# A change to a kernel

A Trainium2 kernel in raw Bass. Each change is traced through the code before it is run; then its result is given, and at the end why.

## The inputs

From the reference program:

~~~python
D_MODEL = 1024
BATCH = 1
SEQ = 512
DEPTH = 2
DEC_BATCH = 8
DEC_SEQ = 8
PAST_LEN = 4096
PAGE_SIZE = 128
CONV_WIDTH = 512
CONV_K = 3
RET_HEADS = 4
RET_DK = 128
RET_DV = 256
RET_QK_WIDTH = RET_HEADS * RET_DK
RET_V_WIDTH = RET_HEADS * RET_DV
RET_CHUNK = 128
MEM_LEN = 256
MEM_HEADS = 4
MEM_HEAD_DIM = 128
MEM_WIDTH = MEM_HEADS * MEM_HEAD_DIM
N_BRANCH = 3
D_FF = 4 * D_MODEL
ROPE_BASE = 10000.0
LN_EPS = 1e-5
GN_EPS = 1e-6
DEEPNORM_ALPHA = (2 * DEPTH) ** 0.25
DEEPNORM_BETA = (8 * DEPTH) ** -0.25
SPLITS = (CONV_WIDTH, CONV_WIDTH, CONV_WIDTH, RET_QK_WIDTH, RET_QK_WIDTH,
          RET_V_WIDTH, RET_V_WIDTH, MEM_WIDTH, N_BRANCH * D_MODEL)
IN_WIDTH = sum(SPLITS)
kernel_name = "hybrid_conv_retention_memory_deepnorm_step"
_drawn_inputs = setup_inputs
def setup_inputs(seed: int = 0) -> dict:
    key = jax.random.key(seed)
    ks = jax.random.split(key, 24)
    f32 = jnp.float32
    nrm = lambda k, shape, scale: jax.random.normal(k, shape, f32) * scale
    return {
        "x_prompt": nrm(ks[0], (BATCH, SEQ, D_MODEL), 1.0),
        "x_sample": nrm(ks[1], (DEC_BATCH, DEC_SEQ, D_MODEL), 1.0),
        "cache_mem_k": nrm(ks[2], (DEPTH, DEC_BATCH, MEM_LEN, MEM_HEADS, MEM_HEAD_DIM), 1.0),
        "cache_mem_v": nrm(ks[3], (DEPTH, DEC_BATCH, MEM_LEN, MEM_HEADS, MEM_HEAD_DIM), 1.0),
        "state_conv": nrm(ks[4], (DEPTH, DEC_BATCH, CONV_K - 1, CONV_WIDTH), 1.0),
        "state_ret": nrm(ks[5], (DEPTH, DEC_BATCH, RET_HEADS, RET_DK, RET_DV), RET_DK ** -0.5),
        "mem_prompt": nrm(ks[6], (BATCH, MEM_LEN, D_MODEL), 1.0),
        "w_in": nrm(ks[7], (DEPTH, D_MODEL, IN_WIDTH), D_MODEL ** -0.5),
        "b_gate": nrm(ks[8], (DEPTH, N_BRANCH * D_MODEL), 0.02),
        "conv_w": nrm(ks[9], (DEPTH, CONV_K, CONV_WIDTH), CONV_K ** -0.5),
        "ret_gn_g": 1.0 + nrm(ks[10], (DEPTH, RET_V_WIDTH), 0.02),
        "w_conv_out": nrm(ks[11], (DEPTH, CONV_WIDTH, D_MODEL), CONV_WIDTH ** -0.5),
        "w_ret_out": nrm(ks[12], (DEPTH, RET_V_WIDTH, D_MODEL), RET_V_WIDTH ** -0.5),
        "w_mem_out": nrm(ks[13], (DEPTH, MEM_WIDTH, D_MODEL), MEM_WIDTH ** -0.5),
        "w_out": nrm(ks[14], (DEPTH, D_MODEL, D_MODEL), DEEPNORM_BETA * D_MODEL ** -0.5),
        "w_mem_kv": nrm(ks[15], (DEPTH, D_MODEL, 2 * MEM_WIDTH), D_MODEL ** -0.5),
        "ln1_g": 1.0 + nrm(ks[16], (DEPTH, D_MODEL), 0.02),
        "ln1_b": nrm(ks[17], (DEPTH, D_MODEL), 0.02),
        "w_up": nrm(ks[18], (DEPTH, D_MODEL, D_FF), D_MODEL ** -0.5),
        "w_down": nrm(ks[19], (DEPTH, D_FF, D_MODEL), DEEPNORM_BETA * D_FF ** -0.5),
        "ln2_g": 1.0 + nrm(ks[20], (DEPTH, D_MODEL), 0.02),
        "ln2_b": nrm(ks[21], (DEPTH, D_MODEL), 0.02),
    }
def setup_inputs(seed=0):
    import zlib
    import numpy as np
    out = dict(_drawn_inputs(seed))
    spreads = {}
    factors = {'b_gate': 8.0, 'ret_gn_g': 8.0}
    for name, (base, spread) in spreads.items():
        noise = np.random.default_rng([zlib.crc32(name.encode()), seed]).standard_normal(out[name].shape)
        drawn = base * np.exp(spread * noise) if base else spread * noise
        out[name] = __import__('jax').numpy.asarray(drawn.astype(out[name].dtype))
    for name, factor in factors.items():
        out[name] = (out[name] * factor).astype(out[name].dtype)
    return out
~~~

## The kernel

This version passes the check below. Parts that the changes do not touch are left out, as marked.

~~~python
import numpy as np
import concourse.bass as bass
from concourse import mybir
F32 = mybir.dt.float32
F32R = mybir.dt.float32r
ALU = mybir.AluOpType
ACT = mybir.ActivationFunctionType
AX = mybir.AxisListType
DEPTH = 2
D = 1024
SEQ, NB, TS = 512, 8, 8
NS = NB * TS
N = NS + SEQ
HALF = N // 2
P = 128
KT = D // P
CW, H, DK, DV, ML = 512, 4, 128, 256, 256
CHUNK = 128
NCH = SEQ // CHUNK
ALPHA = (2 * DEPTH) ** 0.25
LN_EPS, GN_EPS = 1e-5, 1e-6
ATT_SCALE = P ** -0.5
RET_SCALE = DK ** -0.5
LOG_G = [float(np.log1p(-np.exp2(-5.0 - h))) for h in range(H)]
G_CHUNK = [float(np.exp(CHUNK * g)) for g in LOG_G]
G_TS = [float(np.exp(TS * g)) for g in LOG_G]
PAD = NB * (TS + 2) + SEQ + 2
C_CB, C_CC, C_CH, C_RQ, C_MQ, C_GATE = 0, 512, 1024, 1536, 4608, 5120
T_RQK, T_RV, T_RG, T_RO, T_KV, T_MQ, T_CC, T_CH, T_CB = 0, 8, 16, 24, 40, 48, 52, 56, 60
T_AM, T_WO, T_FF, TILES = 64, 96, 104, 168
STATE_RING = 5
KV_RING = 5
SHIFT_TILES = 3
RING = 4
PIECE = KT * P
K_COS = 0
K_SIN = K_COS + N
K_DMP = K_SIN + N
K_DMS = K_DMP + H * P
K_QDP = K_DMS + H * NS
K_QDS = K_QDP + H * P
K_KDP = K_QDS + H * NS
K_KDS = K_KDP + H
K_ID = K_KDS + H * NB
K_MEAN = K_ID + P
K_ALL = K_MEAN + P
V_BG, V_GN, V_CONV, V_LG1, V_LB1, V_LG2, V_LB2 = 0, 24, 32, 44, 52, 60, 68
V_ALL = 76
SIDE = [[], [], [], []]
# ... lines 50 to 70 left out
def use(l, bank, tag):
    return l * len(SIDE[bank]) + SIDE[bank].index(tag) + 1
def layers(nc, xT, memT, kT_cache, v_cache, conv_state, ret_state, w_in, w_conv_out, w_ret_out,
# ... lines 74 to 76 left out
    def place(name, shape, dt, offset=None):
        size = 4 * int(np.prod(shape[1:]))
        if offset is None:
            offset, at[0] = at[0], at[0] + (size + 31) // 32 * 32
        return nc.alloc_sbuf_tensor_at(name, shape, dt, offset=offset)
    def here():
        return at[0]
# ... lines 84 to 86 left out
    x_hi = place("x_hi", [P, KT, N], F32R)
    x_lo = place("x_lo", [P, KT, N], F32R)
# ... lines 89 to 101 left out
    S = place("S", [P, H, DV], F32, a_r + 8192)
# ... lines 103 to 111 left out
    def c_at(name, shape, dt, first):
        return place(name, shape, dt, a_c + 4 * first)
# ... lines 114 to 137 left out
    shift = c_at("shift", [P, N], F32, 9728)
    racc, dacc, sqacc, var, inv = (place(n, [P, N], F32, a_g + 4 * N * i)
                                   for i, n in enumerate(("racc", "dacc", "sqacc", "var", "inv")))
    sq = place("sq", [P, 2, N], F32, a_g + 20 * N)
# ... lines 142 to 158 left out
    per_d = table_sb[:, K_MEAN:K_MEAN + P]
    def const3(first, a, b, p=P):
        return table_sb[0:p, first:first + a * b].rearrange("p (a b) -> p a b", a=a)
    def vcol(i):
        return vec[:, i:i + 1]
    def s_in(b):
        b %= STATE_RING
        return s_in_c[:, b, :, :] if b < 2 else s_in_g[:, :, :] if b == 2 else s_in_v[:, b - 3, :, :]
    def kv_slot(i):
        i %= KV_RING
        return kv_c[:, i, :] if i < 2 else kv_z[:, i - 2, :] if i < 4 else kv_g[:, :]
    gp = nc.alloc_psum_tensor("gp", [P, 4, 512], F32)
    qb = nc.alloc_psum_tensor("qb", [P, 4, 512], F32)
    def pair(par):
        return gp[:, 2 * par:2 * par + 2, 0:HALF]
    def halves(ap):
        return ap.rearrange("p (a b) -> p a b", a=2)
    sem = nc.alloc_semaphore
    split_done = sem("split_done")
    tile_done = sem("tile_done")
    pair_free = [sem(f"pair_free{i}") for i in range(2)]
    stage_full = [sem(f"stage_full{i}") for i in range(RING)]
    hi_done = sem("hi_done")
    split_begun = sem("split_begun")
    side_full = [sem(f"side_full{i}") for i in range(4)]
    side_free = [sem(f"side_free{i}") for i in range(4)]
    dve_step = sem("dve_step")
    act_step = sem("act_step")
    table_in, x_in, vec_in, hist_in, mem_in = (sem(n) for n in ("table_in", "x_in", "vec_in", "hist_in", "mem_in"))
    s_in_full = [sem(f"s_in_full{i}") for i in range(STATE_RING)]
    s_out_done = [sem(f"s_out_done{i}") for i in range(STATE_RING)]
    values_done = sem("values_done")
    oT_ready = sem("oT_ready")
    kv_full = [sem(f"kv_full{i}") for i in range(KV_RING)]
    kv_used = sem("kv_used")
# ... lines 194 to 213 left out
    sum_ready = sem("sum_ready")
    shift_in = sem("shift_in")
    d_ready = sem("d_ready")
    sq_ready = sem("sq_ready")
    sq_added = sem("sq_added")
# ... lines 219 to 222 left out
    y1_ready = sem("y1_ready")
    xh_in = sem("xh_in")
    r_ready = sem("r_ready")
    relu_in = sem("relu_in")
    hid_ready = sem("hid_ready")
    km_out, st_out, tail_out, y_out = sem("km_out"), sem("st_out"), sem("tail_out"), sem("y_out")
    def filled(eng, l, bank, tag):
        eng.wait_ge(side_full[bank], use(l, bank, tag))
    def drained(eng, l, bank, tag):
        eng.wait_ge(side_free[bank], use(l, bank, tag) + 1)
    def tile_is_done(eng, l, t):
        eng.wait_ge(tile_done, l * TILES + t + 1 + RING)
# ... lines 235 to 237 left out
    def _(sp):
        def load(l, t, slot, src):
            sp.wait_ge(split_done, l * TILES + t + 1)
            rows = src.shape[0] * src.shape[1] // P
            sp.dma_start(stage[:, slot, 0:rows * P].rearrange("p (k c) -> p k c", k=rows),
                         src.rearrange("l (k p) c -> p (l k) c", p=P)).then_inc(stage_full[slot], 16)
        def four(l, t, w, col, rows=slice(0, D)):
            for i in range(4):
                load(l, t + i, i, w[bass.ds(l, 1), rows, bass.ds(col + i * P, P)])
        with sp.Fori(0, DEPTH) as l:
            with sp.Fori(0, 6) as j:
                four(l, j * 4 + T_RQK, w_in, j * 512 + C_RQ)
            with sp.Fori(0, 2) as j:
                four(l, j * 8 + T_RO, w_in, j * 512 + C_GATE + D)
                four(l, j * 8 + T_RO + 4, w_ret_out, j * 512)
            with sp.Fori(0, 2) as j:
                four(l, j * 4 + T_KV, w_mem_kv, j * 512)
            four(l, T_MQ, w_in, C_MQ)
            four(l, T_CC, w_in, C_CC)
            with sp.Fori(0, 2) as j:
                four(l, j * 4 + T_CH, w_in, j * (C_CB - C_CH) + C_CH)
            for br, w in ((0, w_conv_out), (1, w_mem_out)):
                with sp.Fori(0, 2) as j:
                    four(l, j * 8 + T_AM + 16 * br, w_in, j * 512 + C_GATE + 2 * D * br)
                    four(l, j * 8 + T_AM + 16 * br + 4, w, j * 512, slice(0, CW))
            with sp.Fori(0, 2) as j:
                four(l, j * 4 + T_WO, w_out, j * 512)
            with sp.Fori(0, 4) as g:
                with sp.Fori(0, 2) as j:
                    four(l, g * 16 + j * 4 + T_FF, w_up, g * D + j * 512)
                with sp.Fori(0, 2) as j:
                    four(l, g * 16 + j * 4 + T_FF + 8, w_down, j * 512, bass.ds(g * D, D))
        sp.wait_ge(r_ready, DEPTH * 16)
        sp.dma_start(yT.rearrange("(k p) n -> p k n", p=P), r[:, :, :]).then_inc(y_out, 16)
        sp.wait_ge(y_out, 16)
        sp.wait_ge(km_out, 32 * DEPTH)
        sp.wait_ge(st_out, 16 * DEPTH)
        sp.wait_ge(tail_out, 16 * DEPTH)
        for i in range(STATE_RING):
            sp.wait_ge(s_out_done[i], 16 * state_loads(i) * DEPTH)
    @block.gpsimd
    def _(pool):
        pool.sem_inc(split_done, RING)
        def split_four(l, first):
            n = l * TILES + first
            for s in range(RING):
                pool.wait_ge(tile_done, n + s + 1)
                pool.wait_ge(stage_full[s], l * (TILES * 4) + first * 4 + 16)
                pool.sem_inc(split_begun, 1)
                nc.gpsimd.tensor_scalar(w_hi[:, s, :], stage[:, s, :], 1.0, 1.0, ALU.mult, ALU.mult).then_inc(hi_done, 1)
                pool.wait_ge(hi_done, n + s + 1)
                nc.gpsimd.tensor_tensor(w_lo[:, s, :], stage[:, s, :], w_hi[:, s, :].bitcast(F32),
                                        ALU.subtract).then_inc(split_done, 1)
        def centre(l, x):
            pool.wait_ge(rest_in, l * 4 + 2 * x + 1)
            for k in range(2, KT):
                nc.gpsimd.tensor_tensor(r[:, k, :], r[:, k, :], racc[:, :], ALU.subtract).then_inc(centred_p, 1)
        with pool.Fori(0, DEPTH) as l:
            with pool.Fori(0, T_FF // RING) as it:
                split_four(l, it * RING)
            centre(l, 0)
            with pool.Fori(0, (TILES - T_FF) // RING) as it:
                split_four(l, it * RING + T_FF)
            centre(l, 1)
    @block.tensor
    def _(pe):
        mm = nc.tensor.matmul
        pe.sem_inc(tile_done, RING)
        def product(l, t, half_t, i, hi, lo, nk=KT, wait_k=None):
            pe.wait_ge(split_done, l * TILES + t + 1 + RING)
            pe.wait_ge(pair_free[i % 2], l * (TILES // 2) + half_t + 1)
            n, last = 0, None
            for k in range(nk):
                if wait_k is not None:
                    wait_k(k)
                for w, x in ((w_hi, hi), (w_hi, lo), (w_lo, hi)):
                    for half in range(2):
                        last = mm(gp[:, 2 * (i % 2) + half, 0:HALF], w[:, i % 4, k * P:(k + 1) * P],
                                  x(k, half), start=(n == 0), stop=(n == 3 * nk - 1))
                    n += 1
            last.then_inc(tile_done, 1)
        def tiles_of(buf, first=None):
            def get(k, half):
                if first is None:
                    return buf[:, k, half * HALF:(half + 1) * HALF]
                return buf[:, bass.ds(first + k, 1), half * HALF:(half + 1) * HALF].rearrange("p a b -> p (a b)")
            return get
        X = (tiles_of(x_hi), tiles_of(x_lo))
        B = (tiles_of(b_hi), tiles_of(b_lo))
        M = (tiles_of(m_hi), tiles_of(m_lo))
        def take(l, bank, tag):
            pe.wait_ge(side_free[bank], use(l, bank, tag))
        def f32(out, lhsT, rhs, start=True, stop=True, shared=False):
            return mm(out, lhsT, rhs, start=start, stop=stop, **({"skip_group_check": True} if shared else {}))
        def transpose(out, in_, p=P):
            return nc.tensor.transpose(out, in_, ident[0:p, 0:p])
        def flip(out, in_, p=P):
            return f32(out, in_, ident[0:p, 0:p])
        pe.wait_ge(table_in, 16)
        with pe.Fori(0, DEPTH) as l:
            for i in range(8):
                product(l, T_RQK + i, (T_RQK + i) // 2, i, *X,
                        wait_k=(lambda k: pe.wait_ge(x_ready, l * 16 + k + 1)) if i == 0 else None)
            with pe.Fori(0, 2) as j:
                for i in (0, 2):
# ... lines 343 to 355 left out
                                n += 1
                        if t == 4:
                            last.then_inc(values_done, 1)
                    last.then_inc(tile_done, 2)
            def swish(i):
                product(l, T_RG + i, (T_RG + i) // 2, i, *X)
            pe.wait_ge(rot_done, l * 8 + 8 + 2)
            pe.wait_ge(v_ready, l * 8 + 8)
            for c in range(NCH):
                cols = slice(NS + c * P, NS + (c + 1) * P)
                take(l, 0, ("sc", c))
                for h in range(H):
                    last = f32(qb[:, 0, h * P:(h + 1) * P], kT[:, h, cols], qT[:, h, cols])
                last.then_inc(side_full[0], 1)
                take(l, 1, ("kt", c))
                for h in range(H):
                    last = transpose(qb[:, 1, h * P:(h + 1) * P], kT[:, h, cols])
                last.then_inc(side_full[1], 1)
                swish(2 * c)
                drained(pe, l, 0, ("sc", c))
                for bank in (2, 3):
                    take(l, bank, ("o", c))
                    for h in (2 * bank - 4, 2 * bank - 3):
                        out = qb[:, bank, (h % 2) * DV:(h % 2 + 1) * DV]
                        last = f32(out, sc[:, h, :], v[:, c + 1, h * DV:(h + 1) * DV], stop=(c == 0))
                        if c > 0:
                            last = f32(out, qd[:, h, :], S[:, h, :], start=False)
                    last.then_inc(side_full[bank], 1)
                drained(pe, l, 1, ("kt", c))
                for bank in (0, 1):
# ... lines 386 to 397 left out
            def sample_out(h):
                return qb[0:NS, 2 + h // 2, (h % 2) * DV:(h % 2 + 1) * DV]
            def ret_gate(i):
                product(l, T_RO + i, (T_RO + i) // 2, i, *X)
# ... lines 402 to 476 left out
            Z = (tiles_of(b_hi, 0), tiles_of(b_lo, 0))
            Y = (tiles_of(b_hi, 4), tiles_of(b_lo, 4))
            def conv(*tiles):
                for n in tiles:
                    product(l, T_AM + n, (T_AM + n) // 2, n, *(Z if n // 4 % 2 else X), nk=4 if n // 4 % 2 else KT)
            pe.wait_ge(mq_ready, l * 4 + 4)
            pe.wait_ge(km_ready, l * 8 + 8)
            def qk(h):
                b0 = 2 * (h % 2)
                for bank in (0, 1):
                    take(l, b0 + bank, ("qk", h))
                    for t in (2 * bank, 2 * bank + 1):
                        last = f32(qb[:, b0 + bank, (t % 2) * ML:(t % 2 + 1) * ML],
                                   mq[:, h, NS + t * P:NS + (t + 1) * P], km[:, h, :])
                    last.then_inc(side_full[b0 + bank], 1)
            def pt(h):
                b0 = 2 * (h % 2)
                pe.wait_ge(p_ready, l * 5 + h + 1)
                for m in (0, 1):
                    take(l, b0 + m, ("pt", h))
                    for t in range(4):
                        last = transpose(qb[:, b0 + m, t * P:(t + 1) * P], pr[:, h % 2, t, m * P:(m + 1) * P])
                    last.then_inc(side_full[b0 + m], 1)
            def pv(h):
                b0 = 2 * (h % 2)
                drained(pe, l, b0, ("pt", h))
                drained(pe, l, b0 + 1, ("pt", h))
                for m in (0, 1):
                    last = f32(qb[:, b0, :], vm[:, m, h * P:(h + 1) * P], pT[:, m, :], start=(m == 0), stop=(m == 1))
                last.then_inc(side_full[b0], 1)
# ... lines 507 to 545 left out
            for n in range(2 * H):
                m, h = n // H, n % H
                last = flip(qb[:, 0, n * NS:(n + 1) * NS], pr_s[0:NS, h, m * P:(m + 1) * P], NS)
            last.then_inc(side_full[0], 1)
            conv(12)
            drained(pe, l, 0, ("pt", "s"))
            take(l, 1, ("pv", "s"))
            for b in range(NB):
# ... lines 554 to 557 left out
                for h in range(H):
                    for m in range(2):
                        last = f32(qb[:, 1, h * NS + b * TS:h * NS + (b + 1) * TS],
                                   kv_slot(i)[:, m * CW + h * P:m * CW + (h + 1) * P],
                                   pT_s[:, m, h, b * TS:(b + 1) * TS], start=(m == 0), stop=(m == 1))
                last.then_inc(side_full[1] if b == NB - 1 else kv_used, 1)
            conv(14, 15)
            with pe.Fori(0, 2) as j:
                for i in range(4):
                    product(l, j * 8 + T_AM + 16 + i, j * 4 + (T_AM + 16 + i) // 2, i, *X)
                drained(pe, l, 1, ("pv", "s"))
                for i in range(4):
                    product(l, j * 8 + T_AM + 20 + i, j * 4 + (T_AM + 20 + i) // 2, i, *Y, nk=4)
            def average(tag, banks, *parts):
                for n, (wait, rows) in enumerate(parts):
                    wait()
                    for half, bank in enumerate(banks):
                        if n == 0:
                            take(l, bank, tag)
                        last = f32(qb[:, bank, 0:HALF], per_d, rows[:, half * HALF:(half + 1) * HALF],
                                   start=(n == 0), stop=(n == len(parts) - 1))
                        if n == len(parts) - 1:
                            last.then_inc(side_full[bank], 1)
            def norm_shift(x):
                average(("shift", x), (0, 1), (lambda: pe.wait_ge(sum_ready, l * 4 + 2 * x + 1), racc))
            def norm_stats(x):
                average(("mean", x), (0, 1), (lambda: pe.wait_ge(sum_ready, l * 4 + 2 * x + 2), dacc),
                        (lambda: pe.wait_ge(d_ready, l * 16 + 8 * x + 8), r[:, KT - 1, :]))
                average(("sq", x), (2, 3), (lambda: pe.wait_ge(sq_added, l * 12 + 6 * x + 6), sqacc),
                        (lambda: pe.wait_ge(sq_ready, l * 16 + 8 * x + 8), sq[:, (KT - 1) % 2, :]))
            for i in range(8):
                if i == SHIFT_TILES + 1:
                    norm_shift(0)
                product(l, T_WO + i, (T_WO + i) // 2, i, *M,
                        wait_k=(lambda k: pe.wait_ge(m_ready, l * 8 + k + 1)) if i == 0 else None)
            norm_stats(0)
            def mlp(g, last):
                for i in range(8):
                    product(l, g * 16 + T_FF + i, g * 8 + (T_FF + i) // 2, i, *X,
                            wait_k=(lambda k: pe.wait_ge(x_ready, l * 16 + 8 + k + 1)) if i == 0 else None)
                for i in range(8):
                    if last and i == SHIFT_TILES + 1:
                        norm_shift(1)
                    product(l, g * 16 + T_FF + 8 + i, g * 8 + (T_FF + 8 + i) // 2, i, *B,
                            wait_k=(lambda k: pe.wait_ge(hid_ready, l * 32 + g * 8 + k + 1 + 2)) if i == 0 else None)
            with pe.Fori(0, 3) as g:
                mlp(g, False)
            mlp(3, True)
            norm_stats(1)
    @block.scalar
    def _(act):
        act_fn = nc.scalar.activation
        act.dma_start(table_sb[:, :], table).then_inc(table_in, 16)
        act.dma_start(r[:, :, :], xT.rearrange("(k p) n -> p k n", p=P)).then_inc(x_in, 16)
        def free_pair(ins, i):
            ins.then_inc(pair_free[i % 2], 1)
        def gate_tile(l, t, i, br, tile):
            tile_is_done(act, l, t)
            ins = act_fn(halves(gate[:, i, :]), pair(i % 2), ACT.Sigmoid, bias=vcol(V_BG + br * KT + tile))
            free_pair(ins, i)
        act.wait_ge(table_in, 16)
        with act.Fori(0, DEPTH) as l:
            act.wait_ge(x_ready, l * 16 + 8)
            act.dma_start(vec[:, :], vectors[bass.ds(l, 1), :, :].rearrange("l p c -> (l p) c")).then_inc(vec_in, 16)
            act.dma_start(hist[:, :, :, :].rearrange("p a b c -> p (a b c)"),
                          conv_state[bass.ds(l, 1), :, :].rearrange("l p c -> (l p) c")).then_inc(hist_in, 16)
            for i in range(8):
                tile_is_done(act, l, T_RQK + i)
# ... lines 626 to 632 left out
            def state_in(b):
                act.dma_start(s_in(b), ret_state[bass.ds(l, 1), b, :, :, :].rearrange("l h d e -> d (l h) e")
                              ).then_inc(s_in_full[b % STATE_RING], 16)
            for b in range(3):
                state_in(b)
            for i in range(4):
                cols = slice(i * 2 * P, (i + 1) * 2 * P)
                act.wait_ge(values_done, l * 4 + i + 1)
                act_fn(v[:, 1:5, cols], gp[:, 0:2, :].rearrange("p a (b c) -> p (a b) c", b=2), ACT.Copy).then_inc(v_ready, 1)
                act.wait_ge(v_ready, l * 8 + 2 * i + 1)
                act.sem_inc(pair_free[0], 1)
# ... lines 644 to 647 left out
            def sigmoid(i):
                tile_is_done(act, l, T_RG + i)
                if i >= 2:
                    act.wait_ge(pair_free[i % 2], l * (TILES // 2) + (T_RG + i - 2) // 2 + 2)
                act_fn(halves(tmp[:, i % 2, :]), pair(i % 2), ACT.Sigmoid).then_inc(sig_in, 1)
            def root(c, p):
                act.wait_ge(var_in, l * 5 + c + 1)
                act_fn(sd[0:p, :], ve[0:p, :], ACT.Sqrt).then_inc(std_in, 1)
# ... lines 656 to 718 left out
            def cache_in(i):
                src = (kT_cache[bass.ds(l, 1), i, :, :].rearrange("l p c -> (l p) c") if i < NB else
                       v_cache[bass.ds(l, 1), i - NB, :, :].rearrange("l (m p) c -> p (l m) c", p=P))
                dst = kv_slot(i) if i < NB else kv_slot(i).rearrange("p (m c) -> p m c", m=2)
                act.dma_start(dst, src).then_inc(kv_full[i % KV_RING], 16)
            def cache_next(i):
                old = i - KV_RING
                if old == NB - 1:
                    filled(act, l, 3, ("qk", "s"))
                else:
                    act.wait_ge(kv_used, l * 14 + old + 1 - (old >= NB))
                cache_in(i)
            for i in range(KV_RING):
                cache_in(i)
            def conv_gate(n):
                gate_tile(l, T_AM + n, n % 4, 0, n // 8 * 4 + n % 4)
            def exps(n, banks, width, p, out):
                act.wait_ge(nb_ready, l * 5 + n + 1)
                for t in range(4):
                    ins = act_fn(out[0:p, t, :], qb[0:p, banks[t // 2], (t % 2) * ML:(t % 2 + 1) * ML], ACT.Exp,
                                 bias=nb[0:p, n % 2, t:t + 1], scale=ATT_SCALE, accum_out=rs[0:p, n % 2, t:t + 1])
                    if t % 2:
                        ins.then_inc(side_free[banks[t // 2]], 1)
            def head_exps(h):
                b0 = 2 * (h % 2)
                exps(h, (b0, b0 + 1), ML, P, pr[:, h % 2, :, :])
            def transposed(h):
                b0 = 2 * (h % 2)
                for m in range(2):
                    filled(act, l, b0 + m, ("pt", h))
                    if m == 0 and h > 0:
                        filled(act, l, 2 - b0, ("pv", h - 1))
                    act_fn(pT[:, m, :], qb[:, b0 + m, :], ACT.Copy).then_inc(side_free[b0 + m], 1)
# ... lines 752 to 784 left out
            def norm(x):
                for bank in (0, 1):
                    filled(act, l, bank, ("shift", x))
                act_fn(halves(shift[:, :]), qb[:, 0:2, 0:HALF], ACT.Copy, scale=KT / SHIFT_TILES).then_inc(shift_in, 1)
                act.wait_ge(shift_in, l * 2 + x + 1)
                for bank in (0, 1):
                    act.sem_inc(side_free[bank], 1)
                for k in range(KT):
                    act.wait_ge(d_ready, l * 16 + 8 * x + k + 1)
                    if k >= 2:
                        act.wait_ge(sq_added, l * 12 + 6 * x + max(1, k - 2))
                    act_fn(sq[:, k % 2, :], r[:, k, :], ACT.Square).then_inc(sq_ready, 1)
                    if k == KT - 2:
                        act_fn(warm[:, :], per_d[:, 0:1], ACT.Sqrt)
                for bank in (0, 1):
                    filled(act, l, bank, ("mean", x))
                act.wait_ge(sum_ready, l * 4 + 2 * x + 2)
                act_fn(halves(racc[:, :]), qb[:, 0:2, 0:HALF], ACT.Copy).then_inc(rest_in, 1)
                act_fn(halves(shift[:, :]), qb[:, 0:2, 0:HALF], ACT.Square).then_inc(rest_in, 1)
                act.wait_ge(lvar_in, l * 2 + x + 1)
                act_fn(var[:, :], var[:, :], ACT.Sqrt).then_inc(lstd_in, 1)
                b = (V_LB1, V_LB2)[x]
                for k in range(KT):
                    act.wait_ge(y1_ready, l * 16 + 8 * x + k + 1)
                    act_fn(x_hi[:, k, :], r[:, k, :], ACT.Identity, bias=vcol(b + k)).then_inc(xh_in, 1)
                for k in range(KT):
                    act.wait_ge(x_ready, l * 16 + 8 * x + 8 + k + 1)
                    ins = act_fn(r[:, k, :], r[:, k, :], ACT.Identity, bias=vcol(b + k))
                    if x == 0:
                        ins.then_inc(act_step, 1)
                        act.wait_ge(act_step, k + 1)
                        ins = act_fn(r[:, k, :], r[:, k, :], ACT.Copy, scale=ALPHA)
                    ins.then_inc(r_ready, 1)
            act.sem_clear(act_step)
            norm(0)
            with act.Fori(0, 4) as g:
                for i in range(8):
                    tile_is_done(act, l, g * 16 + T_FF + i)
                    act.wait_ge(hid_ready, l * 32 + g * 8 + i + 1)
                    act_fn(halves(relu[:, i % 2, :]), pair(i % 2), ACT.Relu).then_inc(relu_in, 1)
                    act.wait_ge(relu_in, l * 32 + g * 8 + i + 1)
                    act.sem_inc(pair_free[i % 2], 1)
            norm(1)
            act.wait_ge(r_ready, l * 16 + 16)
    @block.vector
    def _(dve):
        vec_ = nc.vector
        steps = [0]
        def link(ins):
            steps[0] += 1
            ins.then_inc(dve_step, 1)
            dve.wait_ge(dve_step, steps[0])
        def split(hi, lo, x):
            link(vec_.tensor_copy(hi, x))
            return vec_.tensor_tensor(lo, x, hi.bitcast(F32), ALU.subtract)
        for i in range(2):
            dve.sem_inc(pair_free[i], 1)
        for i in range(4):
            dve.sem_inc(side_free[i], 1)
        dve.sem_inc(rot_done, 2)
        dve.sem_inc(hid_ready, 2)
        dve.wait_ge(x_in, 16)
        for k in range(KT):
            split(x_hi[:, k, :], x_lo[:, k, :], r[:, k, :]).then_inc(x_ready, 1)
        dve.wait_ge(table_in, 16)
        dve.wait_ge(x_ready, 8)
        with dve.Fori(0, DEPTH) as l:
            dve.sem_clear(dve_step)
            steps[0] = 0
            for i in range(8):
# ... lines 855 to 857 left out
                link(vec_.tensor_tensor(rot[:, i % 2, 1, :], rot[:, i % 2, 1, :], table_sb[:, K_SIN:K_SIN + N], ALU.mult))
                vec_.tensor_tensor(dst, rot[:, i % 2, 0, :], rot[:, i % 2, 1, :], ALU.add).then_inc(rot_done, 1)
            def swish(i):
                dve.wait_ge(sig_in, l * 8 + i + 1)
                vec_.scalar_tensor_tensor(halves(sil[:, i, :]), pair(i % 2), vcol(V_GN + i), halves(tmp[:, i % 2, :]),
                                          ALU.mult, ALU.mult).then_inc(pair_free[i % 2], 1)
            dve.wait_ge(vec_in, l * 16 + 16)
            def group_norm(c, p, between=lambda: None):
                for h in range(H):
                    if h % 2 == 0:
# ... lines 868 to 895 left out
                def state():
                    for bank in (0, 1):
                        filled(dve, l, bank, ("kv", c))
                        for h in (2 * bank, 2 * bank + 1):
                            ins = vec_.scalar_tensor_tensor(S[:, h, :], S[:, h, :], G_CHUNK[h],
                                                            qb[:, bank, (h % 2) * DV:(h % 2 + 1) * DV], ALU.mult, ALU.add)
                        ins.then_inc(side_free[bank], 1)
# ... lines 903 to 905 left out
            def gated(k):
                if k == 0:
                    dve.wait_ge(oT_ready, l * 8 + 8)
                    dve.wait_ge(pair_free[1], l * (TILES // 2) + (T_RG + 7) // 2 + 2)
                t = tmp[:, k % 2, 0:SEQ]
                link(vec_.tensor_tensor(t, oT[:, k, NS:N], sil[:, k, NS:N], ALU.mult))
                split(b_hi[:, k, NS:N], b_lo[:, k, NS:N], t).then_inc(b_ready, 1)
# ... lines 913 to 996 left out
            def maxima(n, view, p):
                link(vec_.reduce_max(mx[0:p, n % 2, :], view, axis=AX.X))
                vec_.tensor_scalar(nb[0:p, n % 2, :], mx[0:p, n % 2, :], -ATT_SCALE, None, ALU.mult).then_inc(nb_ready, 1)
            def scores(b0, p):
                return qb[0:p, b0:b0 + 2, :].rearrange("p a (b c) -> p (a b) c", b=2)
            def normalise(n, buf, p):
                link(vec_.reciprocal(ri[0:p, n % 2, :], rs[0:p, n % 2, :]))
                for t in range(4):
                    ins = vec_.tensor_scalar(buf[0:p, t, :], buf[0:p, t, :], ri[0:p, n % 2, t:t + 1], None, ALU.mult)
                ins.then_inc(p_ready, 1)
            def head_max(h):
                for bank in (0, 1):
                    filled(dve, l, 2 * (h % 2) + bank, ("qk", h))
                maxima(h, scores(2 * (h % 2), P), P)
            def head_norm(h):
                for bank in (0, 1):
                    drained(dve, l, 2 * (h % 2) + bank, ("qk", h))
                normalise(h, pr[:, h % 2, :, :], P)
            def head_out(h):
                b0 = 2 * (h % 2)
                filled(dve, l, b0, ("pv", h))
                link(vec_.tensor_copy(b_hi[:, 4 + h, NS:N], qb[:, b0, :]))
                vec_.tensor_tensor(b_lo[:, 4 + h, NS:N], qb[:, b0, :], b_hi[:, 4 + h, NS:N].bitcast(F32),
                                   ALU.subtract).then_inc(side_free[b0], 1)
            def branch_out(br, n):
                t, m, i = T_AM + 16 * br + 4 + n // 4 * 8 + n % 4, n, n % 4
                tile_is_done(dve, l, t)
                vec_.tensor_tensor(halves(tmp[:, i % 2, :]), pair(i % 2), halves(gate[:, i, :]),
                                   ALU.mult).then_inc(pair_free[i % 2], 1)
                dve.wait_ge(pair_free[i % 2], l * (TILES // 2) + t // 2 + 2)
                link(vec_.tensor_tensor(r[:, m, :], r[:, m, :], tmp[:, i % 2, :], ALU.add))
                if br == 1:
                    split(m_hi[:, m, :], m_lo[:, m, :], r[:, m, :]).then_inc(m_ready, 1)
# ... lines 1030 to 1062 left out
            link(vec_.tensor_copy(b_hi[:, 4:8, 0:NS], o4))
            vec_.tensor_tensor(b_lo[:, 4:8, 0:NS], o4, b_hi[:, 4:8, 0:NS].bitcast(F32), ALU.subtract).then_inc(side_free[1], 1)
            branch_out(0, 6)
            branch_out(0, 7)
            for n in range(KT):
                branch_out(1, n)
            dve.wait_ge(m_ready, l * 8 + 8)
            def statistics(x, m, link):
                d0, s0, q0 = l * 16 + 8 * x, l * 4 + 2 * x, l * 12 + 6 * x
                def centre(k):
                    vec_.tensor_tensor(r[:, k, :], r[:, k, :], shift[:, :], ALU.subtract).then_inc(d_ready, 1)
                def add(k):
                    dve.wait_ge(d_ready, d0 + k + 1)
                    ins = vec_.tensor_tensor(dacc[:, :], dacc[:, :], r[:, k, :], ALU.add)
                    if k == KT - 2:
                        ins.then_inc(sum_ready, 1)
                    else:
                        link(ins)
                def add_square(k):
                    dve.wait_ge(sq_ready, d0 + k + 1)
                    if k > 1:
                        dve.wait_ge(sq_added, q0 + k - 1)
                    vec_.tensor_tensor(sqacc[:, :], sq[:, 0, :] if k == 1 else sqacc[:, :], sq[:, k % 2, :],
                                       ALU.add).then_inc(sq_added, 1)
                if m == 1:
                    link(vec_.tensor_tensor(racc[:, :], r[:, 0, :], r[:, 1, :], ALU.add))
                elif m == 2:
                    vec_.tensor_tensor(racc[:, :], racc[:, :], r[:, 2, :], ALU.add).then_inc(sum_ready, 1)
                elif m == 3:
                    dve.wait_ge(shift_in, l * 2 + x + 1)
                    dve.wait_ge(sum_ready, s0 + 1)
                    for k in range(SHIFT_TILES):
                        centre(k)
                    link(vec_.scalar_tensor_tensor(dacc[:, :], shift[:, :], -float(SHIFT_TILES), racc[:, :],
                                                   ALU.mult, ALU.add))
                elif m == 4:
                    centre(3)
                    centre(4)
                    add(3)
                    add(4)
                    add_square(1)
                elif m == 5:
                    centre(5)
                    add_square(2)
                    add(5)
                    add_square(3)
                    add_square(4)
                elif m == 6:
                    centre(6)
                    add_square(5)
                    add(6)
                    add_square(6)
                elif m == 7:
                    centre(7)
            for m in range(KT):
                t = T_WO + m
                tile_is_done(dve, l, t)
                vec_.scalar_tensor_tensor(halves(r[:, m, :]), halves(x_hi[:, m, :].bitcast(F32)), ALPHA, pair(m % 2),
                                          ALU.mult, ALU.add).then_inc(pair_free[m % 2], 1)
                dve.wait_ge(pair_free[m % 2], l * (TILES // 2) + t // 2 + 2)
                link(vec_.scalar_tensor_tensor(r[:, m, :], x_lo[:, m, :].bitcast(F32), ALPHA, r[:, m, :], ALU.mult, ALU.add))
                statistics(0, m, link)
            def norm(x):
                def centre(k):
                    vec_.tensor_tensor(r[:, k, :], r[:, k, :], racc[:, :], ALU.subtract).then_inc(centred, 1)
                dve.wait_ge(rest_in, l * 4 + 2 * x + 1)
                dve.wait_ge(sq_ready, l * 16 + 8 * x + 8)
                centre(0)
                for bank in (2, 3):
                    filled(dve, l, bank, ("sq", x))
                dve.wait_ge(rest_in, l * 4 + 2 * x + 2)
                vec_.scalar_tensor_tensor(halves(var[:, :]), qb[:, 2:4, 0:HALF], LN_EPS, halves(shift[:, :]),
                                          ALU.add, ALU.subtract).then_inc(lvar_in, 1)
                dve.wait_ge(lvar_in, l * 2 + x + 1)
                for bank in range(4):
                    dve.sem_inc(side_free[bank], 1)
                centre(1)
                dve.wait_ge(lstd_in, l * 2 + x + 1)
                link(vec_.reciprocal(inv[:, :], var[:, :]))
                g, b = ((V_LG1, V_LB1), (V_LG2, V_LB2))[x]
                def low(k):
                    dve.wait_ge(xh_in, l * 16 + 8 * x + k + 1)
                    vec_.scalar_tensor_tensor(x_lo[:, k, :], r[:, k, :], vcol(b + k), x_hi[:, k, :].bitcast(F32),
                                              ALU.add, ALU.subtract).then_inc(x_ready, 1)
                for k in range(KT):
                    if k < 2:
                        dve.wait_ge(centred, l * 4 + 2 * x + k + 1)
                    else:
                        dve.wait_ge(centred_p, l * 12 + 6 * x + k - 1)
                    vec_.scalar_tensor_tensor(r[:, k, :], r[:, k, :], vcol(g + k), inv[:, :], ALU.mult,
                                              ALU.mult).then_inc(y1_ready, 1)
                    if k:
                        low(k - 1)
                low(KT - 1)
            norm(0)
            base = steps[0]
            def group(g, first_step, last):
                n = [0]
                def glink(ins):
                    n[0] += 1
                    ins.then_inc(dve_step, 1)
                    dve.wait_ge(dve_step, first_step + n[0])
                for i in range(8):
                    dve.wait_ge(relu_in, l * 32 + g * 8 + i + 1)
                    t = relu[:, i % 2, :]
                    glink(vec_.tensor_tensor(t, t, t, ALU.mult))
                    glink(vec_.tensor_copy(b_hi[:, i, :], t))
                    vec_.tensor_tensor(b_lo[:, i, :], t, b_hi[:, i, :].bitcast(F32), ALU.subtract).then_inc(hid_ready, 1)
                dve.wait_ge(r_ready, l * 16 + 8)
                for m in range(KT):
                    tile_is_done(dve, l, g * 16 + T_FF + 8 + m)
                    vec_.tensor_tensor(halves(r[:, m, :]), halves(r[:, m, :]), pair(m % 2), ALU.add).then_inc(pair_free[m % 2], 1)
                    if last:
                        dve.wait_ge(pair_free[m % 2], l * (TILES // 2) + g * 8 + (T_FF + 8 + m) // 2 + 2)
                        statistics(1, m, glink)
                return n[0]
            with dve.Fori(0, 3) as g:
# ... lines 1180 to 1186 left out
def state_loads(slot):
    return len(range(slot, NB, STATE_RING))
def kv_loads(slot):
    return len(range(slot, 2 * NB, KV_RING))
def shape_table():
    t = np.zeros((P, K_ALL), np.float32)
    pos = np.concatenate([np.tile(4096 + np.arange(TS), NB), np.arange(SEQ)]).astype(np.float32)
# ... lines 1194 to 1213 left out
def kernel(**inputs):
# ... lines 1215 to 1218 left out
    def columns(x):
        return x.reshape(DEPTH, -1, P).transpose(0, 2, 1)
# ... lines 1221 to 1237 left out
    args = [nc.dram_tensor(f"in_{n}", x.shape, F32, kind="ExternalInput").ap() for n, x in ins.items()]
    args += [nc.dram_tensor(f"out_{n}", s, F32, kind="ExternalOutput").ap() for n, s in outs.items()]
# ... lines 1240 to 1250 left out
~~~

## The check

Each version is built for the chip and then run in the instruction-level simulator with its race detector on. The run must end, and the outputs must be finite and agree with the reference within bounds. A version can fail by a data race, a semaphore race, a deadlock, NaN or inf, wrong values, a read of memory that it has not written, or a refusal by the build. The simulator fills memory that was never written with NaN and refuses most reads of bytes that still belong to an earlier tile.

## Change 1, to the kernel above

~~~diff
--- before.py
+++ after.py
@@ -184,7 +184,8 @@
     side_free = [sem(f"side_free{i}") for i in range(4)]
     dve_step = sem("dve_step")
     act_step = sem("act_step")
-    table_in, x_in, vec_in, hist_in, mem_in = (sem(n) for n in ("table_in", "x_in", "vec_in", "hist_in", "mem_in"))
+    table_in, vec_in, hist_in, mem_in = (sem(n) for n in ("table_in", "vec_in", "hist_in", "mem_in"))
+    x_in = [sem(f"x_in{k}") for k in range(KT)]
     s_in_full = [sem(f"s_in_full{i}") for i in range(STATE_RING)]
     s_out_done = [sem(f"s_out_done{i}") for i in range(STATE_RING)]
     values_done = sem("values_done")
@@ -267,9 +268,10 @@
                     four(l, g * 16 + j * 4 + T_FF, w_up, g * D + j * 512)
                 with sp.Fori(0, 2) as j:
                     four(l, g * 16 + j * 4 + T_FF + 8, w_down, j * 512, bass.ds(g * D, D))
-        sp.wait_ge(r_ready, DEPTH * 16)
-        sp.dma_start(yT.rearrange("(k p) n -> p k n", p=P), r[:, :, :]).then_inc(y_out, 16)
-        sp.wait_ge(y_out, 16)
+        for k in range(KT):
+            sp.wait_ge(r_ready, DEPTH * 16 - KT + k + 1)
+            sp.dma_start(yT[k * P:(k + 1) * P, :], r[:, k, :]).then_inc(y_out, 16)
+        sp.wait_ge(y_out, 16 * KT)
         sp.wait_ge(km_out, 32 * DEPTH)
         sp.wait_ge(st_out, 16 * DEPTH)
         sp.wait_ge(tail_out, 16 * DEPTH)
@@ -333,7 +335,6 @@
             return nc.tensor.transpose(out, in_, ident[0:p, 0:p])
         def flip(out, in_, p=P):
             return f32(out, in_, ident[0:p, 0:p])
-        pe.wait_ge(table_in, 16)
         with pe.Fori(0, DEPTH) as l:
             for i in range(8):
                 product(l, T_RQK + i, (T_RQK + i) // 2, i, *X,
@@ -359,6 +360,7 @@
                     last.then_inc(tile_done, 2)
             def swish(i):
                 product(l, T_RG + i, (T_RG + i) // 2, i, *X)
+            pe.wait_ge(table_in, 16)
             pe.wait_ge(rot_done, l * 8 + 8 + 2)
             pe.wait_ge(v_ready, l * 8 + 8)
             for c in range(NCH):
@@ -568,23 +570,29 @@
                 drained(pe, l, 1, ("pv", "s"))
                 for i in range(4):
                     product(l, j * 8 + T_AM + 20 + i, j * 4 + (T_AM + 20 + i) // 2, i, *Y, nk=4)
-            def average(tag, banks, *parts):
-                for n, (wait, rows) in enumerate(parts):
-                    wait()
-                    for half, bank in enumerate(banks):
-                        if n == 0:
-                            take(l, bank, tag)
-                        last = f32(qb[:, bank, 0:HALF], per_d, rows[:, half * HALF:(half + 1) * HALF],
-                                   start=(n == 0), stop=(n == len(parts) - 1))
-                        if n == len(parts) - 1:
-                            last.then_inc(side_full[bank], 1)
+            def average(banks, rows, start=True, stop=True):
+                for half, bank in enumerate(banks):
+                    last = f32(qb[:, bank, 0:HALF], per_d, rows[:, half * HALF:(half + 1) * HALF], start=start, stop=stop)
+                    if stop:
+                        last.then_inc(side_full[bank], 1)
             def norm_shift(x):
-                average(("shift", x), (0, 1), (lambda: pe.wait_ge(sum_ready, l * 4 + 2 * x + 1), racc))
+                pe.wait_ge(sum_ready, l * 4 + 2 * x + 1)
+                for bank in (0, 1):
+                    take(l, bank, ("shift", x))
+                average((0, 1), racc)
             def norm_stats(x):
-                average(("mean", x), (0, 1), (lambda: pe.wait_ge(sum_ready, l * 4 + 2 * x + 2), dacc),
-                        (lambda: pe.wait_ge(d_ready, l * 16 + 8 * x + 8), r[:, KT - 1, :]))
-                average(("sq", x), (2, 3), (lambda: pe.wait_ge(sq_added, l * 12 + 6 * x + 6), sqacc),
-                        (lambda: pe.wait_ge(sq_ready, l * 16 + 8 * x + 8), sq[:, (KT - 1) % 2, :]))
+                pe.wait_ge(sum_ready, l * 4 + 2 * x + 2)
+                for bank in (0, 1):
+                    take(l, bank, ("mean", x))
+                average((0, 1), dacc, stop=False)
+                pe.wait_ge(sq_added, l * 12 + 6 * x + 6)
+                for bank in (2, 3):
+                    take(l, bank, ("sq", x))
+                average((2, 3), sqacc, stop=False)
+                pe.wait_ge(d_ready, l * 16 + 8 * x + 8)
+                average((0, 1), r[:, KT - 1, :], start=False)
+                pe.wait_ge(sq_ready, l * 16 + 8 * x + 8)
+                average((2, 3), sq[:, (KT - 1) % 2, :], start=False)
             for i in range(8):
                 if i == SHIFT_TILES + 1:
                     norm_shift(0)
@@ -607,15 +615,15 @@
     @block.scalar
     def _(act):
         act_fn = nc.scalar.activation
+        for k in range(KT):
+            act.dma_start(r[:, k, :], xT[k * P:(k + 1) * P, :]).then_inc(x_in[k], 16)
         act.dma_start(table_sb[:, :], table).then_inc(table_in, 16)
-        act.dma_start(r[:, :, :], xT.rearrange("(k p) n -> p k n", p=P)).then_inc(x_in, 16)
         def free_pair(ins, i):
             ins.then_inc(pair_free[i % 2], 1)
         def gate_tile(l, t, i, br, tile):
             tile_is_done(act, l, t)
             ins = act_fn(halves(gate[:, i, :]), pair(i % 2), ACT.Sigmoid, bias=vcol(V_BG + br * KT + tile))
             free_pair(ins, i)
-        act.wait_ge(table_in, 16)
         with act.Fori(0, DEPTH) as l:
             act.wait_ge(x_ready, l * 16 + 8)
             act.dma_start(vec[:, :], vectors[bass.ds(l, 1), :, :].rearrange("l p c -> (l p) c")).then_inc(vec_in, 16)
@@ -804,10 +812,7 @@
                 act.wait_ge(lvar_in, l * 2 + x + 1)
                 act_fn(var[:, :], var[:, :], ACT.Sqrt).then_inc(lstd_in, 1)
                 b = (V_LB1, V_LB2)[x]
-                for k in range(KT):
-                    act.wait_ge(y1_ready, l * 16 + 8 * x + k + 1)
-                    act_fn(x_hi[:, k, :], r[:, k, :], ACT.Identity, bias=vcol(b + k)).then_inc(xh_in, 1)
-                for k in range(KT):
+                def residual(k):
                     act.wait_ge(x_ready, l * 16 + 8 * x + 8 + k + 1)
                     ins = act_fn(r[:, k, :], r[:, k, :], ACT.Identity, bias=vcol(b + k))
                     if x == 0:
@@ -815,6 +820,13 @@
                         act.wait_ge(act_step, k + 1)
                         ins = act_fn(r[:, k, :], r[:, k, :], ACT.Copy, scale=ALPHA)
                     ins.then_inc(r_ready, 1)
+                for k in range(KT):
+                    act.wait_ge(y1_ready, l * 16 + 8 * x + k + 1)
+                    act_fn(x_hi[:, k, :], r[:, k, :], ACT.Identity, bias=vcol(b + k)).then_inc(xh_in, 1)
+                    if x == 1 and k >= 2:
+                        residual(k - 2)
+                for k in range(KT - 2 if x == 1 else 0, KT):
+                    residual(k)
             act.sem_clear(act_step)
             norm(0)
             with act.Fori(0, 4) as g:
@@ -843,8 +855,8 @@
             dve.sem_inc(side_free[i], 1)
         dve.sem_inc(rot_done, 2)
         dve.sem_inc(hid_ready, 2)
-        dve.wait_ge(x_in, 16)
         for k in range(KT):
+            dve.wait_ge(x_in[k], 16)
             split(x_hi[:, k, :], x_lo[:, k, :], r[:, k, :]).then_inc(x_ready, 1)
         dve.wait_ge(table_in, 16)
         dve.wait_ge(x_ready, 8)
@@ -1097,30 +1109,34 @@
                                                    ALU.mult, ALU.add))
                 elif m == 4:
                     centre(3)
-                    centre(4)
+                    dve.sem_inc(d_ready, 1)
                     add(3)
                     add(4)
                     add_square(1)
                 elif m == 5:
-                    centre(5)
+                    dve.sem_inc(d_ready, 1)
                     add_square(2)
                     add(5)
                     add_square(3)
                     add_square(4)
                 elif m == 6:
-                    centre(6)
+                    dve.sem_inc(d_ready, 1)
                     add_square(5)
                     add(6)
                     add_square(6)
                 elif m == 7:
-                    centre(7)
+                    dve.sem_inc(d_ready, 1)
+            def less_shift(m, link):
+                if m > SHIFT_TILES:
+                    link(vec_.tensor_tensor(r[:, m, :], r[:, m, :], shift[:, :], ALU.subtract))
             for m in range(KT):
                 t = T_WO + m
+                link(vec_.tensor_scalar(r[:, m, :], x_hi[:, m, :].bitcast(F32), ALPHA, None, ALU.mult))
+                link(vec_.scalar_tensor_tensor(r[:, m, :], x_lo[:, m, :].bitcast(F32), ALPHA, r[:, m, :], ALU.mult, ALU.add))
+                less_shift(m, link)
                 tile_is_done(dve, l, t)
-                vec_.scalar_tensor_tensor(halves(r[:, m, :]), halves(x_hi[:, m, :].bitcast(F32)), ALPHA, pair(m % 2),
-                                          ALU.mult, ALU.add).then_inc(pair_free[m % 2], 1)
+                vec_.tensor_tensor(halves(r[:, m, :]), halves(r[:, m, :]), pair(m % 2), ALU.add).then_inc(pair_free[m % 2], 1)
                 dve.wait_ge(pair_free[m % 2], l * (TILES // 2) + t // 2 + 2)
-                link(vec_.scalar_tensor_tensor(r[:, m, :], x_lo[:, m, :].bitcast(F32), ALPHA, r[:, m, :], ALU.mult, ALU.add))
                 statistics(0, m, link)
             def norm(x):
                 def centre(k):
@@ -1170,6 +1186,8 @@
                     vec_.tensor_tensor(b_lo[:, i, :], t, b_hi[:, i, :].bitcast(F32), ALU.subtract).then_inc(hid_ready, 1)
                 dve.wait_ge(r_ready, l * 16 + 8)
                 for m in range(KT):
+                    if last:
+                        less_shift(m, glink)
                     tile_is_done(dve, l, g * 16 + T_FF + 8 + m)
                     vec_.tensor_tensor(halves(r[:, m, :]), halves(r[:, m, :]), pair(m % 2), ALU.add).then_inc(pair_free[m % 2], 1)
                     if last:
~~~

### Trace

1. The hunks, in order.
   - `x_in` becomes a list of KT semaphores.
   - SP stores `yT` in eight DMAs, each behind one `r_ready` step; `y_out` is awaited at 16*KT.
   - PE's wait on `table_in` moves from before the layer loop to before the chunk loop.
   - `average`, `norm_shift` and `norm_stats` are rewritten: the mean group (banks 0, 1) and the square group (banks 2, 3) are now interleaved.
   - ACT loads `r` in eight DMAs ahead of the table, and its `table_in` wait goes.
   - ACT's last affine pass over `r` becomes `residual(k)`, interleaved two behind for x == 1.
   - DVE waits on `x_in[k]` per tile.
   - `statistics`: `centre(4..7)` become `dve.sem_inc(d_ready, 1)`; `less_shift` subtracts `shift` before the product is added; the ALPHA residual is computed before the tile wait. The MLP loop calls `less_shift(m, glink)` when `last`.

2. Input loads. Eight DMAs with one semaphore each, raised by 16. DVE waits `x_in[k]` ≥ 16 and then reads `r[:, k, :]`, so no two DMAs in flight share a count. Each source `xT[k*P:(k+1)*P, :]` is [128, 576], matching `r[:, k, :]`. This closes.

3. Output stores. In layer 1, `norm(1)` raises `r_ready` from 24 to 32. SP waits 32-8+k+1 = 25+k: 25 for k=0, 29 for k=4, 32 for k=7. ACT is strict FIFO and each increment sits on the activation that writes tile k. The final wait is 128 = 8*16, the full sum, so no partial count matters. This closes.

4. Is the table read before it lands? PE's `product` calls for T_RQK read only weights and x. The value tiles are partly in left-out lines 343 to 355, so whether they use `ident` cannot be read. The first printed PE use of the table (`transpose`) follows the moved wait. ACT's printed table read is `per_d[:, 0:1]` in `norm`, which comes after DVE work that itself follows `dve.wait_ge(table_in, 16)`. Lines 626 to 632 are left out and not guessed at. Nothing printed breaks.

5. The interleaved groups. Mean: take banks 0 and 1, `dacc` with start and no stop. Square: take banks 2 and 3, `sqacc` with start. Then `r[:, 7, :]` closes banks 0 and 1, and `sq[:, 1, :]` closes banks 2 and 3. The Trainium skill's PSUM page ties the bits cleared by a group's first matmul to its own 2 KiB bank, and the four banks differ, so neither start clears the other's sums. For a cycle: `sq_added` reaches 6 from `add_square(1..6)`, issued by m=6, and none of those waits for the mean. `side_full` is raised once per bank per tag, as before. No deadlock here.

6. `residual` interleaved, x == 1. At k=2, ACT writes `x_hi[2]`, then waits x_ready base+1, given by `low(0)`. DVE issues y1(0), y1(1), low(0), y1(2), low(1), so `low(0)` precedes y1(2), which ACT has already seen. At k=7, `residual(5)` needs `low(5)`, issued before y1(7). The tail covers k=6 and 7. The write of `r[k-2]` follows the read by `low(k-2)`. Eight `r_ready` increments remain. The order is sound.

7. Arithmetic of the pre-subtraction. For m=4, r = ALPHA*x_hi, + ALPHA*x_lo, - shift, + product: the same sum as before. `shift` is awaited in `statistics` at m=3, before `less_shift(4)`. m=3 is not pre-subtracted and still gets `centre(3)`. Tiles 0 to 2 are centred at m=3. The subtractions are linked, so the last read of `shift` completes before ACT's later Square overwrites it. In the MLP the same subtraction precedes m=4..7, and `glink` counts all links into n[0]. How `base` is passed on (lines 1180 to 1186) is left out.

8. The counts of `d_ready`, x=0, l=0. Tiles 0, 1, 2 raise it to 3, on the completions of the `centre` instructions; the later `link` at m=3 waits for them. At m=4 the code is:
   - `centre(3)`, an engine instruction with `.then_inc(d_ready, 1)`;
   - `dve.sem_inc(d_ready, 1)` immediately after.

   Total 5 after m=4, then 6, 7, 8 at m=5, 6, 7. The totals agree.

9. Does the bare increment wait for `centre(3)`? No wait stands between them. The Trainium skill's PSUM page states that sequencer instructions, semaphore ops included, wait only for earlier instructions to be dispatched, so such an increment can fire while the engine instruction is in flight. The kernel's other increments after engine work are guarded: `act.wait_ge(relu_in, ...)` before `act.sem_inc(pair_free...)`, `act.wait_ge(shift_in, ...)` before `side_free`, and `dve.wait_ge(lvar_in, ...)` before its loop of increments. Here the guard is absent.

10. What that permits. `d_ready` is 3; the bare increment makes it 4 while `centre(3)` still writes `r[:, 3, :]`. ACT, at k=3, waits `d_ready` ≥ 4, then squares `r[:, 3, :]`. DVE's own `add(3)` waits ≥ 4 too. So a count of 4 can be met by either of two unordered increments, only one of which says tile 3 is centred. ACT's other condition at k=3 is `sq_added` ≥ 1, from `add_square(1)`. That instruction is issued later on the DVE FIFO than `centre(3)` and carries its increment on completion. Does it close the gap for ACT? k=3 gives max(1, 1) = 1, and DVE's FIFO would complete `centre(3)` before `add_square(1)`. So ACT's data read is probably ordered by that second wait, while `add(3)` on DVE is not protected by it.

11. `add(3)` reads `r[:, 3, :]` right behind `centre(3)`. The VectorE page of the Trainium skill says a same-engine read after write is not made safe without a semaphore. Its only guard is `d_ready` ≥ 4, which the bare increment can satisfy. There is thus a same-engine hazard on `r[:, 3, :]` behind that wait.

12. The later bare increments. At m=5, 6, 7 `dve.wait_ge(pair_free...)` follows the writing `tensor_tensor`, so `r[:, m, :]` has landed, and `centre(3)` completed before the linked `add(3)`. Those are clean. The same m=4 pattern repeats for x=1.

13. Weighing. Shapes, banks and totals hold. The fault is at m=4: the unguarded increment shares `d_ready` with the pending completion of `centre(3)`, and the wait for 4 in `add(3)` can be met without that completion. The wait is reached before the read it protects, so a semaphore race is the expected first report, with a data race on `r[:, 3, :]` the nearest alternative. A pass would need the check to treat DVE's bare increment as ordered after the earlier completion.

Verdict before the run: it fails with a semaphore race (chance of passing: 10 in 100).

### Result

The version failed with a data race.

~~~text
RaceCondition: Single-core race (core 0)
READ(r_59) without proper synchronization with prior op WRITE(r_59) which is DVE instruction #424, but this READ is only synchronized with DVE instructions through #423.
Prior Instruction I-9984 : DVE TensorTensor wait:S[pair_free0]>=R[DVE_tmp_9981] out=[dt.float32@r_59_set+1728:[[4608, 128], [1, 576]]] in=[dt.float32@r_59_set+1728:[[4608, 128], [1, 576]], dt.float32@shift_96_set:[[576, 128], [1, 576]]] op=AluOpType.subtract  update:S[d_ready]++1
Current Instruction I-9989 : DVE TensorTensor wait:S[d_ready]>=R[DVE_tmp_9986] out=[dt.float32@dacc_98_set:[[576, 128], [1, 576]]] in=[dt.float32@dacc_98_set:[[576, 128], [1, 576]], dt.float32@r_59_set+1728:[[4608, 128], [1, 576]]] op=AluOpType.add  update:S[dve_step]++1
~~~

## Trying a fix

Steps 9 to 11 found it: offset 1728 is 3*576, so instruction #424, I-9984, is `centre(3)` and I-9989 is `add(3)`, synchronised only through #423. The bare increment at m == 4 needs a wait for `centre(3)` before it; the later ones follow `pair_free` waits.

~~~diff
--- before.py
+++ after.py
@@ -1110,4 +1110,5 @@
                 elif m == 4:
                     centre(3)
+                    dve.wait_ge(d_ready, d0 + 4)
                     dve.sem_inc(d_ready, 1)
                     add(3)
~~~

Before the bare increment `d_ready` can reach d0 + 4 only through `centre(0)` to `centre(3)`, so the new wait proves tile 3 written and cannot deadlock. `add(3)` and ACT's square then read finished data, and the totals stay at 8 per norm. The wait adds no step to `dve_step`. What remains is a second fault the first hid, perhaps in left-out lines such as the value tiles or the use of `base`. Chance of passing: 86 in 100.

The patched version passed the check.

The pass confirms that `centre(3)` lacked a wait before the bare increment, for x = 0 and x = 1; the patched version was not run on a chip. It cures the fault and gives up no overlap on VectorE's compute, since `add(3)`, the next compute instruction there, waits for the same count. By the code, moving the increment between `add(3)` and `add(4)` would also do, as `add(3)` would then be its guard.

## Why change 1 failed

The rule in step 9 decides it: a sequencer increment waits only for dispatch of earlier engine work. Before the change, `centre(3)` and `centre(4)` both raised `d_ready` on completion, in the engine's order, so a count of 4 included tile 3. A chip may be exposed too: the VectorE page measures stale tails when an instruction reads the tail of what the one before it wrote without a semaphore.

The trace in hindsight. Steps 8 to 11 reached the exact lines, tile and count. The error is in step 13, which ranked "a semaphore race" first and "a data race on `r[:, 3, :]`" second.

Step 10 had noted that a count of 4 "can be met by either of two unordered increments", and it was assumed without a check that this would be reported as a fault of the semaphore. Step 13 added that "The wait is reached before the read it protects", but here the report is of the read, not of the wait.

The printed code pointed to the data race. The read in `add(3)` had no certain ordering with the write of `centre(3)`, as step 11 had stated from the VectorE page. That missing edge deserved first rank. How the checker sorts the two classes is shown here only by the message.

Step 9 claims too much in saying that the kernel's other increments after engine work are guarded. In `split_four`, `pool.sem_inc(split_begun, 1)` follows the previous slot's `tensor_tensor` with no wait on its `split_done`. That increment is the only printed use of `split_begun` after its creation, so it does not bear on this fault.

To carry over. When a compute instruction's completion increment is joined by a bare `sem_inc` on the same semaphore, subtract the pending completion and see whether a later wait is still met. If it is, the wait is on the engine that made both increments, and an instruction behind that wait reads the output with nothing else ordering it after the write, expect a data race on the buffer.
